# Rescheduling the hand-over from the mixer to the feed-forward: deferred weight splits, shifted row transposes and finer waits on the transposed input

A Trainium2 kernel in raw Bass, reviewed for correctness before it was run.

## The reference

~~~python
import jax, jax.numpy as jnp
from jax import lax
import numpy as np
D_MODEL = 1024
BATCH = 1
SEQ = 2048
DEPTH = 1
MEM_LEN = 256
GLA_HEADS = 4
GLA_DK = D_MODEL // 16
GLA_DV = D_MODEL // 8
GLA_KW = GLA_HEADS * GLA_DK
GLA_WIDTH = GLA_HEADS * GLA_DV
GLA_GATE_RANK = 16
GLA_TAU = 16.0
GLA_CHUNK = 64
CONV_CH = D_MODEL // 4
CONV_WIDTH = 3
XA_HEADS = 4
XA_DH = D_MODEL // 16
XA_WIDTH = XA_HEADS * XA_DH
MIX_WIDTH = GLA_WIDTH + CONV_CH + XA_WIDTH
IN_SIZES = (GLA_KW, GLA_KW, GLA_WIDTH, GLA_WIDTH, GLA_GATE_RANK,
            CONV_CH, CONV_CH, CONV_CH, XA_WIDTH)
IN_COLS = sum(IN_SIZES)
D_FF = 4 * D_MODEL
LN_EPS = 1e-5
RMS_EPS = 1e-6
kernel_name = "hybrid_gla_shortconv_memxattn_deepnorm"
def layer_norm(x, g, b):
    xf = x.astype(jnp.float32)
    mu = jnp.mean(xf, axis=-1, keepdims=True)
    var = jnp.mean(jnp.square(xf - mu), axis=-1, keepdims=True)
    y = (xf - mu) * lax.rsqrt(var + LN_EPS)
    return (y * g.astype(jnp.float32) + b.astype(jnp.float32)).astype(x.dtype)
def rms_norm(x, g):
    xf = x.astype(jnp.float32)
    y = xf * lax.rsqrt(jnp.mean(jnp.square(xf), axis=-1, keepdims=True) + RMS_EPS)
    return y * g.astype(jnp.float32)
def gla_chunked(q, k, v, log_a):
    B, S, H, dk = q.shape
    dv = v.shape[-1]
    C = GLA_CHUNK
    N = S // C
    def to_chunks(t):
        return t.astype(jnp.float32).reshape(B, N, C, H, t.shape[-1]).transpose(1, 0, 3, 2, 4)
    qc, kc, vc, ac = to_chunks(q), to_chunks(k), to_chunks(v), to_chunks(log_a)
    causal = jnp.tril(jnp.ones((C, C), dtype=bool))
    def step(state, inp):
        q_, k_, v_, a_ = inp
        b = jnp.cumsum(a_, axis=2)
        o_inter = jnp.einsum('bhck,bhkv->bhcv', q_ * jnp.exp(b), state)
        diff = b[:, :, :, None, :] - b[:, :, None, :, :]
        decay = jnp.exp(jnp.where(causal[:, :, None], diff, -jnp.inf))
        scores = jnp.einsum('bhik,bhjk,bhijk->bhij', q_, k_, decay)
        o_intra = jnp.einsum('bhij,bhjv->bhiv', scores, v_)
        b_last = b[:, :, -1:, :]
        k_dec = k_ * jnp.exp(b_last - b)
        state = (jnp.exp(b_last[:, :, 0, :])[..., None] * state
                 + jnp.einsum('bhck,bhcv->bhkv', k_dec, v_))
        return state, o_inter + o_intra
    s0 = jnp.zeros((B, H, dk, dv), jnp.float32)
    _, o = lax.scan(step, s0, (qc, kc, vc, ac))
    return o.transpose(1, 0, 3, 2, 4).reshape(B, S, H, dv)
def causal_short_conv(u, w):
    width = w.shape[0]
    S = u.shape[1]
    up = jnp.pad(u, ((0, 0), (width - 1, 0), (0, 0)))
    return sum(up[:, i:i + S, :] * w[i] for i in range(width))
def memory_cross_attention(q, mk, mv):
    s = jnp.einsum('bshd,bmhd->bhsm', q, mk).astype(jnp.float32) * (q.shape[-1] ** -0.5)
    p = jax.nn.softmax(s, axis=-1).astype(mv.dtype)
    return jnp.einsum('bhsm,bmhd->bshd', p, mv)
def hybrid_mixer(h, mem, w_in, w_gate_up, b_gate, conv_w, gla_norm_g, w_mem_kv, w_out):
    B, S, _ = h.shape
    z = h @ w_in
    offsets = [int(o) for o in np.cumsum(IN_SIZES)[:-1]]
    q, k, v, g, a_low, c_b, c_c, c_h, xq = jnp.split(z, offsets, axis=-1)
    q = q.reshape(B, S, GLA_HEADS, GLA_DK) * (GLA_DK ** -0.5)
    k = k.reshape(B, S, GLA_HEADS, GLA_DK)
    v = v.reshape(B, S, GLA_HEADS, GLA_DV)
    log_a = jax.nn.log_sigmoid((a_low @ w_gate_up + b_gate).astype(jnp.float32)) / GLA_TAU
    log_a = log_a.reshape(B, S, GLA_HEADS, GLA_DK)
    o = gla_chunked(q, k, v, log_a)
    o = rms_norm(o, gla_norm_g).astype(h.dtype)
    y_gla = (o * jax.nn.silu(g.reshape(B, S, GLA_HEADS, GLA_DV))).reshape(B, S, GLA_WIDTH)
    y_conv = c_b * causal_short_conv(c_c * c_h, conv_w)
    M = mem.shape[1]
    mk, mv = jnp.split(mem @ w_mem_kv, 2, axis=-1)
    y_xa = memory_cross_attention(xq.reshape(B, S, XA_HEADS, XA_DH),
                                  mk.reshape(B, M, XA_HEADS, XA_DH),
                                  mv.reshape(B, M, XA_HEADS, XA_DH)).reshape(B, S, XA_WIDTH)
    return jnp.concatenate([y_gla, y_conv, y_xa], axis=-1) @ w_out
def setup_inputs(seed: int = 0) -> dict:
    key = jax.random.key(seed)
    ks = jax.random.split(key, 20)
    f32 = jnp.float32
    beta = (8.0 * DEPTH) ** -0.25
    def nrm(k, shape, scale):
        return jax.random.normal(k, shape, f32) * scale
    L = DEPTH
    return {
        "x": jax.random.normal(ks[0], (BATCH, SEQ, D_MODEL), f32),
        "mem": jax.random.normal(ks[1], (BATCH, MEM_LEN, D_MODEL), f32),
        "w_in": nrm(ks[2], (L, D_MODEL, IN_COLS), D_MODEL ** -0.5),
        "w_gate_up": nrm(ks[3], (L, GLA_GATE_RANK, GLA_KW), GLA_GATE_RANK ** -0.5),
        "b_gate": nrm(ks[4], (L, GLA_KW), 0.1),
        "conv_w": nrm(ks[5], (L, CONV_WIDTH, CONV_CH), CONV_WIDTH ** -0.5),
        "gla_norm_g": 1.0 + nrm(ks[6], (L, GLA_DV), 0.02),
        "w_mem_kv": nrm(ks[7], (L, D_MODEL, 2 * XA_WIDTH), D_MODEL ** -0.5),
        "w_out": nrm(ks[8], (L, MIX_WIDTH, D_MODEL), beta * MIX_WIDTH ** -0.5),
        "ln1_g": 1.0 + nrm(ks[9], (L, D_MODEL), 0.02),
        "ln1_b": nrm(ks[10], (L, D_MODEL), 0.02),
        "w_ff1": nrm(ks[11], (L, D_MODEL, D_FF), D_MODEL ** -0.5),
        "w_ff2": nrm(ks[12], (L, D_FF, D_MODEL), beta * D_FF ** -0.5),
        "ln2_g": 1.0 + nrm(ks[13], (L, D_MODEL), 0.02),
        "ln2_b": nrm(ks[14], (L, D_MODEL), 0.02),
    }
def reference(x, mem, w_in, w_gate_up, b_gate, conv_w, gla_norm_g, w_mem_kv, w_out,
              ln1_g, ln1_b, w_ff1, w_ff2, ln2_g, ln2_b):
    alpha = (2.0 * DEPTH) ** 0.25
    for l in range(DEPTH):
        mix = hybrid_mixer(x, mem, w_in[l], w_gate_up[l], b_gate[l], conv_w[l],
                           gla_norm_g[l], w_mem_kv[l], w_out[l])
        x = layer_norm(alpha * x + mix, ln1_g[l], ln1_b[l])
        ff = jnp.square(jax.nn.relu(x @ w_ff1[l])) @ w_ff2[l]
        x = layer_norm(alpha * x + ff, ln2_g[l], ln2_b[l])
    return x
_drawn_inputs = setup_inputs
def setup_inputs(seed=0):
    import zlib
    import numpy as np
    out = dict(_drawn_inputs(seed))
    spreads = {}
    factors = {'b_gate': 6.1,
     'gla_norm_g': 22.899,
     'ln1_g': 2.734,
     'ln1_b': 2.766,
     'ln2_g': 7.522,
     'ln2_b': 7.883,
     'mem': 3.957,
     'w_mem_kv': 3.886}
    for name, (base, spread) in spreads.items():
        noise = np.random.default_rng([zlib.crc32(name.encode()), seed]).standard_normal(out[name].shape)
        drawn = base * np.exp(spread * noise) if base else spread * noise
        out[name] = __import__('jax').numpy.asarray(drawn.astype(out[name].dtype))
    for name, factor in factors.items():
        out[name] = (out[name] * factor).astype(out[name].dtype)
    return out
~~~

## The kernel before

This version passed the check below.

Parts that the change does not touch are left out, as marked.

~~~python
from contextlib import ExitStack
import concourse.bass as bass
from concourse import mybir
F32 = mybir.dt.float32
F32R = mybir.dt.float32r
U8 = mybir.dt.uint8
ALU = mybir.AluOpType
ACT = mybir.ActivationFunctionType
AX_X = mybir.AxisListType.X
P = 128
BLK = 512
CH = 128
NCH = BLK // CH
LEVELS = [1, 2, 4, 8, 16, 32, 64]
DK, DV, HEADS = 64, 128, 4
RANK = 16
LN_EPS, RMS_EPS = 1e-5, 1e-6
ALPHA = 2.0 ** 0.25
TAU = 16.0
RAW = 2
RING = 4
J_OUT_A, J_XQ, J_Q, J_OUT_B, J_K, J_C0, J_H0, J_V = 0, 4, 6, 8, 12, 14, 15, 16
J_B0, J_G0, J_G1, J_C1, J_H1, J_B1, J_G2, J_G3 = range(20, 28)
GATE_TILE = [J_G0, J_G1, J_G2, J_G3]
SC_XT, SC_XA, SC_GLA, SC_USES = 0, 4, 12, 20
OB_XA, OB_GLA, OB_USES = 0, 4, 12
AUX_LOW, AUX_GATE, AUX_GLA, AUX_PAIR, AUX_USES = 0, 1, 3, 7, 17
ACT_STEPS_FIRST, ACT_STEPS = 12, 24
DVE_STEPS_FIRST, DVE_STEPS = 88, 100
K_ORDER = [3, 0, 2, 1]
K_READY = [2, 5, 6, 8]
Y_TILE = [6, 7, 4, 0, 1, 5, 2, 3]
# ... lines 33 to 40 left out
def hybrid_layer(nc, x, mem, w_in, w_gate_up, b_gate, conv_w, gla_norm_g, w_mem_kv, w_out,
                 ln1_g, ln1_b, w_ff1, w_ff2, ln2_g, ln2_b, normed, out):
    S, D = x.shape[1], x.shape[2]
    KT = D // P
    NBLK = S // BLK
    DFF = w_ff1.shape[2]
    M = mem.shape[1]
    HALF = S // 2
    NT = HALF // P
    NFB = DFF // (2 * P)
# ... lines 51 to 58 left out
    COL_Q, COL_V, COL_G = 0, 512, 1024
    COL_LOW = 1536
    COL_B, COL_C, COL_H, COL_XQ = 1552, 1808, 2064, 2320
    SLOT_COL = {J_Q: 0, J_Q + 1: 128, J_K: 256, J_K + 1: 384, J_XQ: COL_XQ, J_XQ + 1: COL_XQ + 128,
                J_C0: COL_C, J_H0: COL_H, J_B0: COL_B, J_C1: COL_C + 128, J_H1: COL_H + 128, J_B1: COL_B + 128,
                J_G0: COL_G, J_G1: COL_G + 128, J_G2: COL_G + 256, J_G3: COL_G + 384}
    def slot_source(j):
        for half, j0 in ((0, J_OUT_A), (1, J_OUT_B)):
            if j0 <= j < j0 + 4:
                k = 2 * K_ORDER[j - j0]
# ... lines 69 to 72 left out
    with ExitStack() as ctx:
        def sb(name, shape, dt=F32):
            return ctx.enter_context(nc.sbuf_tensor(name, shape, dt))
        def sem(name):
            return ctx.enter_context(nc.semaphore(name))
# ... lines 78 to 93 left out
        with ExitStack() as shared:
            def shared_sb(name, shape, dt=F32):
                return shared.enter_context(nc.sbuf_tensor(name, shape, dt))
# ... lines 97 to 152 left out
        main = [ctx.enter_context(nc.psum_tensor(f"main{i}", [P, 512], F32)) for i in range(RING)]
        sc = [ctx.enter_context(nc.psum_tensor(f"sc{i}", [P, 512], F32)) for i in range(2)]
        ob = ctx.enter_context(nc.psum_tensor("ob", [P, 512], F32))
        aux = ctx.enter_context(nc.psum_tensor("aux", [P, 512], F32))
# ... lines 157 to 184 left out
        ff.row_landed, ff.init_step, ff.init_done = sem("row_landed"), sem("init_step"), sem("init_done")
        ff.x_hi_ready, ff.x_lo_ready = sem("x_hi_ready"), sem("x_lo_ready")
        ff.sem, ff.raw, ff.w_hi, ff.w_lo, ff.ident, ff.eps_ln = sem, raw, w_hi, w_lo, ident, eps_ln
        ff.raw_landed, ff.hi_done, ff.lo_done = raw_landed, hi_done, lo_done
# ... lines 189 to 197 left out
        def slot_n(t, j):
            if isinstance(t, int) and t == 0 and j < 8:
                return j
            return 28 * t - 4 + j
        def turn(t, j):
            if isinstance(t, int) and t == 0 and j < 8:
                return j // 4
            return 7 * t - 1 + j // 4
        def raw_turn(t, j):
            if isinstance(t, int) and t == 0 and j < 8:
                return j // RAW
            return (4 // RAW) * (7 * t - 1) + j // RAW
        def following(t, j):
            if isinstance(t, int) and t == 0 and j < 8:
                return 0, j + 8
            return (t, j + 4) if j + 4 < 28 else (t + 1, j + 4 - 28)
# ... lines 214 to 224 left out
        def _(sp):
            def load(t, j, source):
                if not (isinstance(t, int) and slot_n(t, j) < RAW):
                    sp.wait_ge(lo_done, slot_n(t, j) - RAW + 1)
                shape = source.shape
# ... lines 230 to 240 left out
            for i in range(4):
                load(NBLK, i, slot_source(J_OUT_A + i))
            load(NBLK, 4, slot_source(J_OUT_B))
            load(NBLK, 5, slot_source(J_OUT_B + 1))
# ... lines 245 to 252 left out
        def _(pool):
# ... lines 254 to 306 left out
            def decayed_high(t, hp):
                if isinstance(t, int) and t == 0 and hp == 0:
                    pool.wait_ge(const_done, 3)
                else:
# ... lines 311 to 367 left out
        def _(pe):
# ... lines 369 to 390 left out
            def row_piece(t, j0, i, c, a_hi, a_lo, kt0):
# ... lines 392 to 399 left out
                for k in range(2):
                    ins = three(main[c][:, :], a_hi[:, kt0 + k, tok], a_lo[:, kt0 + k, tok], hi[:, k, :],
                                lo[:, k, :], i == 0 and k == 0, i == 3 and k == 1)
                if i == 3:
                    ins.then_inc(main_done, 1)
                elif c == 3:
                    ins.then_inc(row_used, 1)
            def output_piece(t, j0, i, c):
                if j0 == J_OUT_A and c == 0:
                    pe.wait_ge(y_ready, 8 * (t - 1) + K_READY[i])
                row_piece(t, j0, i, c, y_hi, y_lo, 2 * K_ORDER[i])
# ... lines 411 to 477 left out
            def xattn_attend(t, j):
# ... lines 479 to 485 left out
                ins.then_inc(ob_done, 1)
            def mixer_block(t, with_out):
                def x_transposes(j):
                    pe.wait_ge(x_landed[j], 16 * (t + 1))
                    transposes(SC_USES * t + 2 + SC_XT + j, j)
                for j in range(4):
                    x_transposes(j)
                    if with_out:
                        for c in range(4):
                            output_piece(t, J_OUT_A, j, c)
                pe.wait_ge(sc_free[0], SC_USES * t + 2 + 4)
                pe.wait_ge(sc_free[1], SC_USES * t + 2 + 4)
# ... lines 498 to 510 left out
                k_fill = [lambda q=q: column_quarter(t, J_K, q) for q in range(4)]
                if with_out:
                    fill = q_fill + out_fill + k_fill
                    parts = [(fill[6 * j:6 * j + 4], fill[6 * j + 4:6 * j + 6]) for j in range(4)]
# ... lines 515 to 518 left out
                for j in range(4):
                    xattn_score(t, j)
                    for piece in parts[j][0]:
                        piece()
                    xattn_transpose(t, j)
                    for piece in parts[j][1]:
                        piece()
                    xattn_attend(t, j)
                for j in (J_K + 1, J_C0, J_H0) if with_out else (J_H0,):
                    column_tile(t, j)
                for i in range(4):
# ... lines 530 to 571 left out
                    hi = w_hi[:, i, P * k:P * k + P]
                    lo = w_lo[:, i, P * k:P * k + P]
                    ins = three(main[i][:, 0:M], hi, lo, xT_hi[:, k, 0:M], xT_lo[:, k, 0:M], k == 0, k == KT - 1)
                ins.then_inc(main_done, 1)
            for i in range(2):
                pe.wait_ge(lo_done, 3 + i)
                for m in range(2):
                    for k in range(4):
                        tok = slice(P * m, P * m + P)
                        ins = three(main[2 + m][:, 0:256], xT_hi[:, 4 * i + k, tok], xT_lo[:, 4 * i + k, tok],
                                    w_hi[:, 2 + i, 256 * k:256 * k + 256], w_lo[:, 2 + i, 256 * k:256 * k + 256],
                                    i == 0 and k == 0, i == 1 and k == 3)
                    if i == 1:
                        ins.then_inc(main_done, 1)
            pe.wait_ge(const_done, 2)
            pe.wait_ge(low_split, 1)
            mixer_block(0, False)
            with pe.Fori(1, NBLK) as t:
                mixer_block(t, True)
            pe.wait_ge(sc_free[0], SC_USES * NBLK + 2)
            pe.wait_ge(sc_free[1], SC_USES * NBLK + 2)
            pe.wait_ge(ob_free, OB_USES * NBLK)
            pe.wait_ge(aux_free, AUX_USES * NBLK)
            for piece in range(32):
                half, i, c = piece // 16, piece // 4 % 4, piece % 4
                if half == 0 and c == 0:
                    pe.wait_ge(y_ready, 8 * (NBLK - 1) + K_READY[i])
                row_piece(NBLK, 4 * half, i, c, y_hi, y_lo, 2 * K_ORDER[i])
                if 8 <= piece < 24:
                    transpose_rows(pe, ff, 0, piece - 8)
        def reuse(eng, t, j):
            if isinstance(t, int) and t == 0 and j < 16:
                if 4 <= j < 8:
                    eng.wait_ge(main_done, j - 3 if j < 6 else 4)
                elif j >= 12:
                    eng.wait_ge(main_done, slot_n(0, j - 8) + 1)
                return
            p = j - 4
            group = {0: 0, 8: 1, 16: 2}.get(p - p % 4)
            if isinstance(t, int) and t == NBLK and p >= 4:
                group = 1
            if p < 0 or group is None or p % 4 == 3:
                eng.wait_ge(main_done, slot_n(t, p) + 1)
            else:
                eng.wait_ge(row_used, 9 * t - 6 + 3 * group + p % 4 + 1)
        @block.scalar
        def _(act):
            def split(t, j):
                act.wait_ge(raw_landed[j % RAW], 16 * (raw_turn(t, j) + 1))
                reuse(act, t, j)
                act.activation(w_hi[:, j % RING, :], raw[:, j % RAW, :], ACT.Copy).then_inc(hi_done, 1)
            def next_split(t, j):
                split(*following(t, j))
            def tile_done(t, j):
                act.wait_ge(main_done, slot_n(t, j) + 1)
            def xT_part(n, uses, b, j):
                act.wait_ge(sc_done[b], uses + 1)
                act.activation(xT_hi[:, 4 * b:4 * b + 4, P * j:P * j + P],
                               sc[b][:, :].rearrange("p (k n) -> p k n", k=4), ACT.Copy).then_inc(xt_hi_done, 1)
            def gate_in(t, i):
                if i < 2 and isinstance(t, int) and t == 0:
                    act.wait_ge(const_done, 3)
                    return
# ... lines 635 to 639 left out
            def y_part(t, i):
                if i < 2:
                    if not (isinstance(t, int) and t == 0):
                        tile_done(t, J_OUT_B + 3)
                    src = xy_raw[:, i, :]
# ... lines 645 to 699 left out
                buf = gin[:, use % 2, :]
                steps.mark(act.activation(buf, main[GATE_TILE[g] % 4][:, :], ACT.Exp, scale=-1.0))
                steps.settle()
                steps.mark(act.activation(buf, buf, ACT.Ln, bias=ones[:, 0:1]))
                steps.settle()
                act.activation(buf, buf, ACT.Exp, scale=-1.0).then_inc(gin_ready, 1)
            def conv_c(t, ch):
                j = (J_C0, J_C1)[ch]
                tile_done(t, j)
                gate_in(t, 3 * ch)
                act.activation(gin[:, ch, :], main[j % 4][:, :], ACT.Copy).then_inc(main_free[j % 4], 1)
            def copy_tile(t, j, dst, scale=1.0):
                tile_done(t, j)
                act.activation(dst, main[j % 4][:, :], ACT.Copy, scale=scale).then_inc(main_free[j % 4], 1)
            def normalise(t, c, steps):
                act.wait_ge(ln_stats, 4 * (t - 1) + c + 1)
                steps.mark(act.activation(rstd[:, c:c + 1], mvar[:, c, 1:2], ACT.Ln, bias=eps_ln[:, :]))
                steps.settle()
                steps.mark(act.activation(rstd[:, c:c + 1], rstd[:, c:c + 1], ACT.Exp, scale=-0.5))
                steps.settle()
                steps.mark(act.activation(nmean[:, c:c + 1], nmean[:, c:c + 1], ACT.Copy, scale=rstd[:, c:c + 1]))
                steps.settle()
                act.activation(rows[:, c, :], rows[:, c, :], ACT.Identity, scale=rstd[:, c:c + 1],
                               bias=nmean[:, c:c + 1]).then_inc(ln_out, 1)
            def mixer_block(t, with_out, steps):
                for j in range(4):
                    for b in range(2):
                        xT_part(8 * t + 4 + 2 * j + b, SC_USES * t + 2 + SC_XT + j, b, j)
                    if with_out and j > 0:
                        next_split(t, J_OUT_A + j - 1)
                    elif not with_out and j in (1, 2):
                        split(0, J_Q + j - 1)
                if with_out:
                    next_split(t, J_OUT_A + 3)
                act.wait_ge(aux_done, AUX_USES * t + AUX_LOW + 1)
                act.wait_ge(y_ready, 8 * t)
                act.activation(lowT, aux[0:2 * RANK, :], ACT.Copy).then_inc(aux_free, 1)
                for i in range(2):
                    copy_tile(t, J_XQ + i, xqT[:, i, :], DK ** -0.5)
                    gate_copy(t, i, steps)
                    next_split(t, J_XQ + i)
                copy_tile(t, J_Q, qT[:, 0, :], DK ** -0.5)
                next_split(t, J_Q)
                for j in range(4):
                    act.wait_ge(xmax_ready, 4 * t + j + 1)
                    for e in range(2):
                        act.wait_ge(sc_done[e], SC_USES * t + 2 + SC_XA + 2 * j + 1)
                        for i in range(2):
                            ins = act.activation(xp[:, 2 * i + e, :], sc[e][:, M * i:M * i + M], ACT.Exp,
                                                 bias=xnmax[:, 2 * e + i:2 * e + i + 1],
                                                 accum_out=xsum[:, 2 * i + e:2 * i + e + 1])
                        ins.then_inc(sc_free[e], 1)
                    act.wait_ge(sc_done[0], SC_USES * t + 2 + SC_XA + 2 * j + 2)
                    act.activation(xpT[:, 0, :], sc[0][:, :], ACT.Copy).then_inc(sc_free[0], 1)
                    if j == 0:
                        copy_tile(t, J_Q + 1, qT[:, 1, :], DK ** -0.5)
                        next_split(t, J_Q + 1)
                    elif with_out:
                        next_split(t, J_OUT_B + j - 1)
                    elif j >= 2:
# ... lines 760 to 764 left out
                    for e in range(2):
# ... lines 766 to 770 left out
                        else:
                            ins.then_inc(ob_free, 1)
                if with_out:
                    next_split(t, J_OUT_B + 3)
                    copy_tile(t, J_K, kT[:, 0, :])
                    next_split(t, J_K)
                y_part(t, 0)
                y_part(t, 1)
                if with_out:
                    copy_tile(t, J_K + 1, kT[:, 1, :])
                    next_split(t, J_K + 1)
                conv_c(t, 0)
                next_split(t, J_C0)
                next_split(t, J_H0)
                if with_out:
                    for c in range(4):
                        normalise(t, c, steps)
# ... lines 788 to 797 left out
                sigmoid(t, 0, steps)
                copy_o(t, 0, 3)
                next_split(t, J_G0)
                square(t, 0)
                exponentials(t, 1)
                inverse_rms(t, 0, 0)
                sigmoid(t, 1, steps)
                next_split(t, J_G1)
                y_part(t, 2)
                inverse_rms(t, 0, 1)
                next_split(t, J_C1)
                copy_k_dec(t, 1)
                y_part(t, 3)
                conv_c(t, 1)
                y_part(t, 4)
                copy_o(t, 1, 0)
                next_split(t, J_H1)
                copy_o(t, 1, 1)
                next_split(t, J_B1)
                copy_o(t, 1, 2)
                sigmoid(t, 2, steps)
                next_split(t, J_G2)
                copy_o(t, 1, 3)
                square(t, 1)
                inverse_rms(t, 1, 0)
                inverse_rms(t, 1, 1)
                y_part(t, 5)
                sigmoid(t, 3, steps)
                next_split(t, J_G3)
                y_part(t, 6)
                y_part(t, 7)
            nc.scalar.preload_act_table_set("natural_log_exp_and_others")
            split(0, 0)
            split(0, 1)
            for m in range(2):
                for b in range(2):
                    xT_part(0, m, b, m)
            split(0, 2)
            split(0, 3)
            act.wait_ge(small_landed, 16 * 7)
            act.activation(low[:, :, 0:RANK], low_raw, ACT.Copy).then_inc(low_hi_done, 1)
            for i in range(4):
                act.wait_ge(main_done, i + 1)
                if i < 2:
                    act.activation(mkT[:, i, :], main[i][:, 0:M], ACT.Copy).then_inc(main_free[i], 1)
                    split(0, 4 + i)
                else:
                    act.activation(mv[:, i - 2, :], main[i][:, 0:256], ACT.Copy).then_inc(main_free[i], 1)
            act.wait_ge(const_done, 2)
            steps = Steps(act, act_step, 0)
            mixer_block(0, False, steps)
            assert steps.count == ACT_STEPS_FIRST, steps.count
            with act.Fori(1, NBLK) as t:
                steps = Steps(act, act_step, ACT_STEPS_FIRST + ACT_STEPS * (t - 1))
                mixer_block(t, True, steps)
                assert steps.count == ACT_STEPS, steps.count
            steps = Steps(act, act_step, ACT_STEPS_FIRST + ACT_STEPS * (NBLK - 1))
            act.wait_ge(ff.col_landed, 32)
            split(NBLK, 4)
            for i in range(4):
                split(NBLK, 5 + i)
                for k in range(4):
                    x_high(act, ff, 0, 4 * i + k)
            for i in range(9, 12):
                split(NBLK, i)
            for c in range(4):
                normalise(NBLK, c, steps)
        @block.vector
        def _(dve):
            def split(t, j):
                dve.wait_ge(hi_done, slot_n(t, j) + 1)
                dve.tensor_tensor(w_lo[:, j % RING, :], raw[:, j % RAW, :], w_hi[:, j % RING, :].bitcast(F32),
                                  ALU.subtract).then_inc(lo_done, 1)
            def next_split(t, j):
                split(*following(t, j))
            def tile_done(t, j):
                dve.wait_ge(main_done, slot_n(t, j) + 1)
            def xT_part(n, b, j):
                dve.wait_ge(xt_hi_done, n + 1)
                dst = (slice(None), slice(4 * b, 4 * b + 4), slice(P * j, P * j + P))
                dve.tensor_tensor(xT_lo[dst], sc[b][:, :].rearrange("p (k n) -> p k n", k=4), xT_hi[dst].bitcast(F32),
                                  ALU.subtract).then_inc(sc_free[b], 1)
            def log_decays(t, hp, steps):
                dve.wait_ge(soft_ready, 2 * t + hp + 1)
                steps.mark(dve.scalar_tensor_tensor(out=gate[:, hp, :], in0=gate[:, hp, :], scalar=0.0,
                                                    in1=rr[:, hp, :], op0=ALU.min, op1=ALU.subtract))
                steps.settle()
# ... lines 885 to 923 left out
            def mask_scores(t, hp, c, steps):
                use = SC_USES * t + 2 + SC_GLA + 4 * hp + c + 1
                if isinstance(t, int) and t == 0 and hp == 0 and c == 0:
                    dve.wait_ge(const_done, 3)
                dve.wait_ge(sc_done[1], use)
# ... lines 929 to 1008 left out
            def statistics(t, j0, c, steps):
                dve.wait_ge(main_free[c], turn(t, j0) + 1)
                for i in range(2):
                    steps.mark(dve.bn_stats(stats[:, c, i, :], rows[:, c, 512 * i:512 * i + 512]))
                steps.settle()
                dve.nop(nofuse=True)
                steps.mark(dve.bn_aggr(mvar[:, c, :], stats[:, c, :, :]))
                steps.settle()
                dve.tensor_scalar(nmean[:, c:c + 1], mvar[:, c, 0:1], -1.0, None, ALU.mult).then_inc(ln_stats, 1)
            def softmax_max(t, j, steps):
                for e in range(2):
                    dve.wait_ge(sc_done[e], SC_USES * t + 2 + SC_XA + 2 * j + 1)
                    steps.mark(dve.tensor_reduce(xmax[:, 2 * e:2 * e + 2],
                                                 sc[e][:, :].rearrange("p (i m) -> p i m", i=2), AX_X, ALU.max))
                steps.settle()
                dve.tensor_scalar(xnmax[:, :], xmax[:, :], -1.0, None, ALU.mult).then_inc(xmax_ready, 1)
            def softmax_norm(t, j, steps):
                for e in range(2):
                    dve.wait_ge(sc_free[e], SC_USES * t + 2 + SC_XA + 2 * j + 1)
                steps.mark(dve.reciprocal(xrec[:, :], xsum[:, :]))
                steps.settle()
                for h in range(4):
                    ins = dve.tensor_scalar(xp[:, h, :], xp[:, h, :], xrec[:, h:h + 1], None, ALU.mult)
                ins.then_inc(xp_ready, 1)
            def mixer_block(t, with_out, steps):
                for j in range(4):
                    for b in range(2):
                        xT_part(8 * t + 4 + 2 * j + b, b, j)
                    if with_out and j > 0:
                        next_split(t, J_OUT_A + j - 1)
                    elif not with_out and j in (1, 2):
                        split(0, J_Q + j - 1)
                if with_out:
                    next_split(t, J_OUT_A + 3)
                    for c in range(4):
                        output_tile(t, J_OUT_A, 0, c)
                for i in range(2):
                    next_split(t, J_XQ + i)
                    log_decays(t, i, steps)
                for j in range(4):
                    softmax_max(t, j, steps)
                    if j == 0:
                        exponents_q(t, 0)
                    if j == 3 and with_out:
                        output_tile(t, J_OUT_B, 1, 0)
                        output_tile(t, J_OUT_B, 1, 1)
                    softmax_norm(t, j, steps)
                    if j == 0:
                        next_split(t, J_Q)
                    if j == 3 and with_out:
                        output_tile(t, J_OUT_B, 1, 2)
                        output_tile(t, J_OUT_B, 1, 3)
                    dve.wait_ge(sc_done[1], SC_USES * t + 2 + SC_XA + 2 * j + 2)
                    dve.tensor_copy(xpT[:, 1, :], sc[1][:, :]).then_inc(sc_free[1], 1)
                    if j == 0:
                        exponents_k(t, 0)
                        next_split(t, J_Q + 1)
                    elif with_out:
                        next_split(t, J_OUT_B + j - 1)
                    elif j >= 2:
                        next_split(t, J_K + j - 2)
                if with_out:
                    next_split(t, J_OUT_B + 3)
                decayed(t, 0)
                if with_out:
                    next_split(t, J_K)
                    next_split(t, J_K + 1)
# ... lines 1076 to 1079 left out
                next_split(t, J_H0)
                if with_out:
                    statistics(t, J_OUT_B, 2, steps)
                    statistics(t, J_OUT_B, 3, steps)
# ... lines 1084 to 1097 left out
                exponents_k(t, 1)
                next_split(t, J_B0)
                decayed(t, 1)
                next_split(t, J_G0)
                next_split(t, J_G1)
                mask_scores(t, 1, 0, steps)
                normalise_o(t, 0)
                gated(t, 0)
                silu(t, 1)
                gated(t, 1)
                update_state(t, 1, 0)
                mask_scores(t, 1, 1, steps)
                next_split(t, J_C1)
                conv_input(t, 1, J_H1, steps)
                update_state(t, 1, 1)
                mask_scores(t, 1, 2, steps)
                next_split(t, J_H1)
                update_state(t, 1, 2)
                mask_scores(t, 1, 3, steps)
                conv(t, 1, J_B1, steps)
                update_state(t, 1, 3)
                next_split(t, J_B1)
                silu(t, 2)
                next_split(t, J_G2)
                normalise_o(t, 1)
                gated(t, 2)
                silu(t, 3)
                gated(t, 3)
                next_split(t, J_G3)
            dve.memset(q_lev[:, :, 1, :], 0.0)
            dve.memset(k_lev[:, :, :], 0.0)
            dve.memset(state[:, :, :, :], 0.0)
            dve.memset(u[:, :, :], 0.0)
            for e in range(2):
                for h in range(2):
                    dve.memset(head_sum[64 * e:64 * e + 64, h:h + 1], float(e == h))
            split(0, 0)
            split(0, 1)
            for m in range(2):
                for b in range(2):
                    xT_part(2 * m + b, b, m)
            split(0, 2)
            split(0, 3)
            dve.wait_ge(low_hi_done, 1)
            dve.tensor_tensor(low[:, :, RANK:2 * RANK], low_raw, low[:, :, 0:RANK].bitcast(F32), ALU.subtract
                              ).then_inc(low_split, 1)
            split(0, 4)
            split(0, 5)
            dve.wait_ge(const_done, 2)
            steps = Steps(dve, dve_step, 0)
            mixer_block(0, False, steps)
            assert steps.count == DVE_STEPS_FIRST, steps.count
            with dve.Fori(1, NBLK) as t:
                steps = Steps(dve, dve_step, DVE_STEPS_FIRST + DVE_STEPS * (t - 1))
                mixer_block(t, True, steps)
                assert steps.count == DVE_STEPS, steps.count
            steps = Steps(dve, dve_step, DVE_STEPS_FIRST + DVE_STEPS * (NBLK - 1))
            split(NBLK, 4)
            for i in range(4):
                split(NBLK, 5 + i)
                for k in range(4):
                    if i == 1:
                        output_tile(NBLK, 0, 0, k)
                    x_low(dve, ff, 0, 4 * i + k)
            split(NBLK, 9)
            split(NBLK, 10)
            for c in range(4):
                output_tile(NBLK, 4, 1, c)
            split(NBLK, 11)
            for c in range(4):
                statistics(NBLK, 4, c, steps)
        feed_forward(nc, block, ff, w1_v, w2_rows, out_rows, KT, HALF, NT, NFB)
def transpose_rows(pe, ff, hf, i):
    group, k = i // 8, i % 8
    pe.wait_ge(ff.fm_free[i % 4], 4 * hf + i // 4)
    for c in range(4):
        if k == 0:
            pe.wait_ge(ff.n_landed[hf][4 * group + c], 16)
        ins = pe.transpose(ff.fm[i % 4][:, P * c:P * c + P], ff.acc[hf][:, 4 * group + c, P * k:P * k + P],
                           ff.ident[:, :])
    ins.then_inc(ff.fm_done, 1)
def transposes_before(hf, i):
    return 80 * hf + i
def x_high(act, ff, hf, i):
    group, k = i // 8, i % 8
    act.wait_ge(ff.fm_done, transposes_before(hf, i) + 1)
    if i >= 2:
        act.wait_ge(ff.x_lo_ready, 16 * hf + i - 1)
    act.activation(ff.relu[:, i % 2, :], ff.fm[i % 4][:, :], ACT.Identity, scale=ff.g1_col[:, k:k + 1],
                   bias=ff.b1_col[:, k:k + 1]).then_inc(ff.fm_free[i % 4], 1)
# ... lines 1188 to 1190 left out
def x_low(dve, ff, hf, i):
# ... lines 1192 to 1194 left out
    dve.tensor_tensor(ff.xT_lo[:, k, tok], ff.relu[:, i % 2, :], ff.xT_hi[:, k, tok].bitcast(F32), ALU.subtract
                      ).then_inc(ff.x_lo_ready, 1)
def init_rows(pool, ff, hf):
    rows = ff.acc[hf]
# ... lines 1199 to 1212 left out
def feed_forward(nc, block, ff, w1_v, w2_rows, out_rows, KT, HALF, NT, NFB):
# ... lines 1214 to 1218 left out
    raw_landed, hi_done, lo_done, fm_done = ff.raw_landed, ff.hi_done, ff.lo_done, ff.fm_done
    row_landed, init_done, x_lo_ready = ff.row_landed, ff.init_done, ff.x_lo_ready
    fo_done = sem("fo_done")
    fo_free = [sem(f"fo_free{i}") for i in range(4)]
# ... lines 1223 to 1238 left out
    POOL_TAIL = 4
# ... lines 1240 to 1255 left out
        for i, c in enumerate(range(POOL_TAIL, NT)):
            sp.wait_ge(tail_ready, i + 1)
            sp.dma_start(out_rows[HALF + P * c:HALF + P * c + P, :], acc[1][:, c, :]).then_inc(tail_stored, 16)
        sp.wait_ge(tail_stored, 16 * (NT - POOL_TAIL))
    @block.gpsimd
    def _(pool):
        init_rows(pool, ff, 1)
        for hf in range(2):
            for c in range(NT if hf == 0 else POOL_TAIL):
                pool.wait_ge(ln_out, NT * hf + c + 1)
                pool.tensor_tensor(acc[hf][:, c, :], acc[hf][:, c, :], g2_row[:, :], ALU.mult
                                   ).then_inc(scale_step, 1)
                pool.wait_ge(scale_step, NT * hf + c + 1)
                pool.tensor_tensor(acc[hf][:, c, :], acc[hf][:, c, :], b2_row[:, :], ALU.add
                                   ).then_inc(out_ready, 1)
                pool.wait_ge(out_ready, NT * hf + c + 1)
                pool.dma_start(out_rows[HALF * hf + P * c:HALF * hf + P * c + P, :], acc[hf][:, c, :]
                               ).then_inc(out_stored[c], 16)
        for c in range(NT):
            pool.wait_ge(out_stored[c], 32 if c < POOL_TAIL else 16)
    @block.tensor
    def _(pe):
        three = three_products(pe)
        def hidden(hf, fb):
            for i in range(4):
                f, sb_ = i % 2, i // 2
                if i < 2:
                    pe.wait_ge(lo_done, slot_n(hf, fb, f) + 1)
                pe.wait_ge(hraw_ready, h_n(hf, fb, 0))
                tok = slice(512 * sb_, 512 * sb_ + 512)
                for k in range(KT):
                    col = slice(P * k, P * k + P)
                    ins = three(fm[i][:, :], w_hi[:, f, col], w_lo[:, f, col], xT_hi[:, k, tok], xT_lo[:, k, tok],
                                k == 0, k == KT - 1)
                ins.then_inc(fm_done, 1)
        def project(hf, fb, i):
            c, d = i // 2, i % 2
            if i == 0:
                pe.wait_ge(lo_done, slot_n(hf, fb, 3) + 1)
            if i % 8 == 0:
                pe.wait_ge(h_lo_ready, h_n(hf, fb, 2 + i // 4))
            if isinstance(fb, int) and hf == 0 and fb == 0 and i < 4:
                pe.wait_ge(ff.main_free[i], ff.first_slot // 4)
            pe.wait_ge(fo_free[i % 4], 4 * NFB * hf + 4 * fb + i // 4)
            tok = slice(P * c, P * c + P)
            for f in range(2):
                ins = three(fo[i % 4][:, :], h_hi[:, f, tok], h_lo[:, f, tok],
                            w_hi[:, 2 + f, 512 * d:512 * d + 512], w_lo[:, 2 + f, 512 * d:512 * d + 512],
                            f == 0, f == 1)
            ins.then_inc(fo_done, 1)
        def both(hf, fb):
            hidden(hf, fb)
            for i in range(16):
                project(hf, fb, i)
        pe.wait_ge(x_lo_ready, 16)
        both(0, 0)
        with pe.Fori(1, NFB - 1) as fb:
            both(0, fb)
        hidden(0, NFB - 1)
        for i in range(16):
            project(0, NFB - 1, i)
            if i == 0:
                pe.wait_ge(hraw_ready, h_n(1, 0, 0))
            transpose_rows(pe, ff, 1, i)
        pe.wait_ge(x_lo_ready, 32)
        both(1, 0)
        with pe.Fori(1, NFB) as fb:
            both(1, fb)
    @block.scalar
    def _(act):
        def split(hf, fb, s):
            act.wait_ge(raw_landed[s % 2], 16 * (ff.first_slot // 2 + 2 * NFB * hf + 2 * fb + s // 2 + 1))
            if s < 2 and isinstance(fb, int) and fb == 0:
                act.wait_ge(fm_done, fm_n(0, NFB - 1, s + 3))
            elif s < 2:
                act.wait_ge(fm_done, fm_n(hf, fb - 1, s + 3))
            else:
                act.wait_ge(fo_done, fo_n(hf, fb, 0))
            act.activation(w_hi[:, s, :], raw[:, s % 2, :], ACT.Copy).then_inc(hi_done, 1)
        def hidden(hf, fb):
            for i in range(4):
                f, sb_ = i % 2, i // 2
                act.wait_ge(fm_done, fm_n(hf, fb, i) + 1)
                act.activation(relu[:, i % 2, :], fm[i][:, :], ACT.Relu).then_inc(relu_ready, 1)
                act.wait_ge(hraw_ready, h_n(hf, fb, i) + 1)
                act.activation(h_hi[:, f, 512 * sb_:512 * sb_ + 512], h_raw[:, i % 2, :], ACT.Copy
                               ).then_inc(h_hi_ready, 1)
        def normalise(hf, c):
            act.wait_ge(ln_stats, NT * hf + c + 1)
            act.activation(rstd[:, c:c + 1], mvar[:, c, 1:2], ACT.Ln, bias=eps_ln[:, :]).then_inc(ln_step, 1)
            act.wait_ge(ln_step, 3 * (NT * hf + c) + 1)
            act.activation(rstd[:, c:c + 1], rstd[:, c:c + 1], ACT.Exp, scale=-0.5).then_inc(ln_step, 1)
            act.wait_ge(ln_step, 3 * (NT * hf + c) + 2)
# ... lines 1349 to 1353 left out
        def block_but_last(hf, fb):
            if not (isinstance(fb, int) and hf == 0):
                split(hf, fb, 2)
                split(hf, fb, 3)
# ... lines 1358 to 1379 left out
    def _(dve):
# ... lines 1381 to 1384 left out
        def hidden_tile(hf, fb, i):
            f, sb_ = i % 2, i // 2
            tok = slice(512 * sb_, 512 * sb_ + 512)
            dve.wait_ge(relu_ready, h_n(hf, fb, i) + 1)
            if not (isinstance(fb, int) and hf == 0 and fb == 0 and i < 2):
                dve.wait_ge(h_lo_ready, h_n(hf, fb, i) - 1)
            dve.scalar_tensor_tensor(out=h_raw[:, i % 2, :], in0=fm[i][:, :], scalar=0.0,
# ... lines 1392 to 1396 left out
        def add(hf, fb, i):
            c, d = i // 2, i % 2
            dve.wait_ge(fo_done, fo_n(hf, fb, i) + 1)
            if isinstance(fb, int) and fb == 0 and d == 0:
                dve.wait_ge(init_done, NT * hf + c + 1)
            dst = acc[hf][:, c, 512 * d:512 * d + 512]
# ... lines 1403 to 1412 left out
        def block_but_last(hf, fb):
            if not (isinstance(fb, int) and hf == 0):
                split(hf, fb, 2)
                split(hf, fb, 3)
            for i in range(4):
                hidden_tile(hf, fb, i)
                if hf == 1 and isinstance(fb, int):
                    statistics(0, 2 * i)
                    statistics(0, 2 * i + 1)
# ... lines 1422 to 1451 left out
_INS = ["x", "mem", "w_in", "w_gate_up", "b_gate", "conv_w", "gla_norm_g", "w_mem_kv", "w_out",
        "ln1_g", "ln1_b", "w_ff1", "w_ff2", "ln2_g", "ln2_b"]
def kernel(**inputs):
# ... lines 1455 to 1461 left out
    for name in _INS:
        a = _np.ascontiguousarray(inputs[name])
        arrays[f"in_{name}_dram"] = a
        args.append(nc.dram_tensor(f"in_{name}_dram", a.shape, _mybir.dt.from_np(a.dtype), kind="ExternalInput").ap())
    B, S, D = inputs["x"].shape
    args.append(nc.dram_tensor("normed_dram", (S, D), _mybir.dt.float32, kind="Internal").ap())
    args.append(nc.dram_tensor("out_0_dram", (B, S, D), _mybir.dt.float32, kind="ExternalOutput").ap())
# ... lines 1469 to 1472 left out
~~~

## The change

The split of the fourth output-projection slot moves out of the busy end of each mixer block, so the last y parts finish sooner. It now runs after the first x transposes of the next block, and at the head of the tail after the last block. The feed-forward row transposes start two pieces later in the tail. The first hidden matmuls of each half wait only for the 512 tokens they read, so they can start while the second group of transposed tokens is still being split.

~~~diff
--- before.py
+++ after.py
@@ -596,10 +596,10 @@
                 half, i, c = piece // 16, piece // 4 % 4, piece % 4
                 if half == 0 and c == 0:
                     pe.wait_ge(y_ready, 8 * (NBLK - 1) + K_READY[i])
                 row_piece(NBLK, 4 * half, i, c, y_hi, y_lo, 2 * K_ORDER[i])
-                if 8 <= piece < 24:
-                    transpose_rows(pe, ff, 0, piece - 8)
+                if 10 <= piece < 26:
+                    transpose_rows(pe, ff, 0, piece - 10)
         def reuse(eng, t, j):
             if isinstance(t, int) and t == 0 and j < 16:
                 if 4 <= j < 8:
                     eng.wait_ge(main_done, j - 3 if j < 6 else 4)
@@ -724,8 +724,10 @@
             def mixer_block(t, with_out, steps):
                 for j in range(4):
                     for b in range(2):
                         xT_part(8 * t + 4 + 2 * j + b, SC_USES * t + 2 + SC_XT + j, b, j)
+                    if with_out and j == 0:
+                        split(t, J_OUT_A + 3)
                     if with_out and j > 0:
                         next_split(t, J_OUT_A + j - 1)
                     elif not with_out and j in (1, 2):
                         split(0, J_Q + j - 1)
@@ -822,9 +824,8 @@
                 inverse_rms(t, 1, 0)
                 inverse_rms(t, 1, 1)
                 y_part(t, 5)
                 sigmoid(t, 3, steps)
-                next_split(t, J_G3)
                 y_part(t, 6)
                 y_part(t, 7)
             nc.scalar.preload_act_table_set("natural_log_exp_and_others")
             split(0, 0)
@@ -852,8 +853,9 @@
                 mixer_block(t, True, steps)
                 assert steps.count == ACT_STEPS, steps.count
             steps = Steps(act, act_step, ACT_STEPS_FIRST + ACT_STEPS * (NBLK - 1))
             act.wait_ge(ff.col_landed, 32)
+            split(NBLK, 3)
             split(NBLK, 4)
             for i in range(4):
                 split(NBLK, 5 + i)
                 for k in range(4):
@@ -1033,8 +1035,10 @@
             def mixer_block(t, with_out, steps):
                 for j in range(4):
                     for b in range(2):
                         xT_part(8 * t + 4 + 2 * j + b, b, j)
+                    if with_out and j == 0:
+                        split(t, J_OUT_A + 3)
                     if with_out and j > 0:
                         next_split(t, J_OUT_A + j - 1)
                     elif not with_out and j in (1, 2):
                         split(0, J_Q + j - 1)
@@ -1122,9 +1126,8 @@
                 normalise_o(t, 1)
                 gated(t, 2)
                 silu(t, 3)
                 gated(t, 3)
-                next_split(t, J_G3)
             dve.memset(q_lev[:, :, 1, :], 0.0)
             dve.memset(k_lev[:, :, :], 0.0)
             dve.memset(state[:, :, :, :], 0.0)
             dve.memset(u[:, :, :], 0.0)
@@ -1151,8 +1154,9 @@
                 steps = Steps(dve, dve_step, DVE_STEPS_FIRST + DVE_STEPS * (t - 1))
                 mixer_block(t, True, steps)
                 assert steps.count == DVE_STEPS, steps.count
             steps = Steps(dve, dve_step, DVE_STEPS_FIRST + DVE_STEPS * (NBLK - 1))
+            split(NBLK, 3)
             split(NBLK, 4)
             for i in range(4):
                 split(NBLK, 5 + i)
                 for k in range(4):
@@ -1280,8 +1284,10 @@
             for i in range(4):
                 f, sb_ = i % 2, i // 2
                 if i < 2:
                     pe.wait_ge(lo_done, slot_n(hf, fb, f) + 1)
+                if isinstance(fb, int) and f == 0:
+                    pe.wait_ge(x_lo_ready, 16 * hf + 8 * sb_ + 8)
                 pe.wait_ge(hraw_ready, h_n(hf, fb, 0))
                 tok = slice(512 * sb_, 512 * sb_ + 512)
                 for k in range(KT):
                     col = slice(P * k, P * k + P)
@@ -1306,9 +1312,8 @@
         def both(hf, fb):
             hidden(hf, fb)
             for i in range(16):
                 project(hf, fb, i)
-        pe.wait_ge(x_lo_ready, 16)
         both(0, 0)
         with pe.Fori(1, NFB - 1) as fb:
             both(0, fb)
         hidden(0, NFB - 1)
@@ -1316,9 +1321,8 @@
             project(0, NFB - 1, i)
             if i == 0:
                 pe.wait_ge(hraw_ready, h_n(1, 0, 0))
             transpose_rows(pe, ff, 1, i)
-        pe.wait_ge(x_lo_ready, 32)
         both(1, 0)
         with pe.Fori(1, NFB) as fb:
             both(1, fb)
     @block.scalar
~~~

## The check

The check is the build for the chip, then a run in the instruction-level simulator with its race detector on. The run must end, and the outputs must be finite and agree with the reference within bounds. The ways it can end:

A. it passes
B. a data race: two accesses to the same memory (SBUF, PSUM or DRAM) that nothing orders, a PSUM bank conflict among them
C. a semaphore race: a wait that different increments can meet, or an increment or clear that is not ordered with a wait and can change what the wait sees
D. deadlock or hang: instructions wait on each other for ever, whether the build finds the cycle, the simulator stops, or the run times out
E. NaN or inf turns up in an output or on the way
F. wrong values: finite, but they differ from the reference by more than the check allows
G. a read of memory that was never written or still holds another tile's data, or an access out of bounds
H. the build refuses the kernel: no space, an operand or instruction that the hardware rules do not allow, or a check of the builder such as low-precision accumulation
I. the chip stops the program with an error

## The review, before the run

Sizes: NBLK = 4, 28 slots per block, RING = 4, RAW = 2. The first feed-forward slot is `slot_n(4, 8)` = 116.

**Split order in the loop.** `next_split(t, J_G3)` was `split(t+1, 3)`. It now runs in block t+1 after both `xT_part`s of j = 0 and before `next_split(t, 0)`, which is slot 4. `hi_done` and `lo_done` therefore still rise in slot order on both engines.
- `reuse(act, t, 3)` has p = -1 and waits `main_done >= 28t-4`, which is J_G3 of the previous block. PE is already past it.
- PE needs slot 3 only at output piece i = 3, after x_transposes(3). ACT and DVE reach the split after j = 0. There is no cycle here.
- No `Steps` marks move, so the ACT_STEPS and DVE_STEPS asserts hold.

**Tail, transposes at pieces 10..25.**
- Transpose 4 (piece 14) needs x_high(0), which follows split 5 (`row_used` after piece 7).
- Piece 19 needs main[3] freed by `output_tile(..., 3)`. On DVE that follows x_low(6), hence transpose 6 at piece 16.
- Piece 18 likewise needs transpose 5 at piece 15.
- Split 8 follows x_high(11), hence transpose 11 at piece 21, and `row_used` after piece 19.

All of these come earlier in PE order, so the shift is safe.

**Tail, `split(NBLK, 3)` after `act.wait_ge(ff.col_landed, 32)`.** SP's `load(NBLK, 5)` waits `lo_done >= 112`, which is exactly slot 3's split. If the column loads are issued on SP after `load(NBLK, 5)`, ACT waits for columns that SP cannot issue, and the run hangs. That part of SP is not shown. Before the change, slot 3 was split ahead of this wait, so the order did not matter.

**Finer `x_lo_ready` wait, as to operands.** i = 0,1 read tokens 0..511, which are x_low 0..7, and wait 16·hf+8. i = 2,3 read the other group and wait 16·hf+16. xT_hi and xT_lo are covered.

**Finer wait, as to PSUM.** This is the least trusted place. The old `pe.wait_ge(x_lo_ready, 16)` also ensured that every x_high had finished reading `fm`. The transposes write `ff.fm[i % 4]` and the hidden matmuls write `fm[i]`, so the banks are the same.

Before writing fm[0], `hidden(0, 0)` i = 0 now waits for three things:
- `lo_done >= 117`, slot 8. DVE issues `split(NBLK, 5 + i)` at i = 3 before x_low(12..15), and ACT issues its half before x_high(12).
- `x_lo_ready >= 8`, which covers x_low(7).
- `hraw_ready >= h_n(0,0,0)`, which is 0 and already met.

x_high(12) reads fm[0] with `act.activation(ff.relu[:, i % 2, :], ff.fm[i % 4][:, :], ...)`. It comes after ACT's split of slot 8. PE waits on its `fm_free[0]` increment only inside `transpose_rows`, and the next such wait is in half 1. Transpose 15 proves only x_high(11). Nothing visible in pieces 26..31 waits for x_high(12).

So PE's `start` matmul into fm[0] and ACT's read of fm[0] have no happens-before edge. PE program order covers only transpose 12 itself. The six intervening pieces make real overlap unlikely, but they are delay and not order.

i = 1 is safe: slot 9's `lo_done` follows x_low(15) on DVE. i = 2,3 wait for 16. Half 1 has the same shape with x_high(1, 12), where the order depends on unshown splits.

The Trainium skill's PSUM page says the chip does not arbitrate a TensorE write against a ScalarE read of one bank and quadrant; it reports a collision.

**Relu buffer.** ACT's `hidden` overwrites relu after the tail `normalise`. That waits for DVE `statistics`, which come after x_low(15). Safe.

**main/fo.** The first four projects still wait `ff.main_free[i]`. Safe.

**Numerics, shapes, space.** No operand, dtype or allocation changes.

The missing order on fm[0] follows from shown lines. The hang depends on where the columns are loaded, and it would come first if it exists.

A 8%, B 51%, C 2%, D 34%, E 1%, F 2%, G 1%, H 0.5%, I 0.5%

Forecast: B

## The result

The version failed with a data race.

~~~text
PsumBankConflict: PSUM bank conflict (core 0): PE WRITE(sc0) and the earlier Activation READ(sc0) both use PSUM bank 4, partitions 0-31, and nothing orders them: the earlier instruction is Activation instruction #675 and engine PE is only synchronized with Activation instructions through #674. Two engines may not access one 2048-byte PSUM bank within the same 32-partition quadrant at the same time, reads included and whether or not their bytes overlap (here partitions 0-127 on Activation and 0-127 on PE): the bank is one single-ported RAM per partition and the hardware does not arbitrate. On trn2 the NEFF runs to completion and NRT reports TRAINIUM_NC_ERROR_TYPE_PSUM_COLLISION (NRT_EXEC_COMPLETED_WITH_ERR, code 1004), a colliding read can return corrupted data and a colliding Activation or DVE write is mostly dropped; measured for every pairing of a PE write, an Activation read or write and a DVE read or write in one block, clean across quadrants and across banks. Order the two with a semaphore wait, or put them on different banks. (neuron-cc's scheduler fences such pairs, in a pass concourse does not run; Tile serializes the accesses to each PSUM bank.)
Prior Instruction I-4414 : ACT Activation wait:S[x_lo_ready]>=11 out=[dt.float32@relu_set:[[1024, 128], [1, 512]]] in=[dt.float32@sc0_set:[[512, 128], [1, 512]], dt.float32@b1_col_set+4:[[8, 128], [1, 1]], dt.float32@g1_col_set+4:[[8, 128], [1, 1]], 0] func=ActivationFunctionType.Identity  update:S[fm_free0]++1
Current Instruction I-6224 :  PE Matmult wait:S[hraw_ready]>=0 out=[dt.float32@sc0_set:[[512, 128], [1, 512]]] in=[dt.float32r@f_xT_lo_set:[[8192, 128], [1, 512]], dt.float32r@w_hi_set:[[4096, 128], [1, 128]]] start_tensor_calc=True stop_tensor_calc=False tile_size=(128, 128) tile_position=(0, 0) 
~~~

## The repair

A later version passed the same check. Against the failing version:

~~~diff
--- before.py
+++ after.py
@@ -1279,19 +1279,20 @@
             pool.wait_ge(out_stored[c], 32 if c < POOL_TAIL else 16)
     @block.tensor
     def _(pe):
         three = three_products(pe)
         def hidden(hf, fb):
             for i in range(4):
                 f, sb_ = i % 2, i // 2
                 if i < 2:
                     pe.wait_ge(lo_done, slot_n(hf, fb, f) + 1)
-                if isinstance(fb, int) and f == 0:
+                if isinstance(fb, int):
+                    pe.wait_ge(ff.fm_free[i], 4 * hf + 4)
                     pe.wait_ge(x_lo_ready, 16 * hf + 8 * sb_ + 8)
                 pe.wait_ge(hraw_ready, h_n(hf, fb, 0))
                 tok = slice(512 * sb_, 512 * sb_ + 512)
                 for k in range(KT):
                     col = slice(P * k, P * k + P)
                     ins = three(fm[i][:, :], w_hi[:, f, col], w_lo[:, f, col], xT_hi[:, k, tok], xT_lo[:, k, tok],
                                 k == 0, k == KT - 1)
                 ins.then_inc(fm_done, 1)
         def project(hf, fb, i):
@@ -1334,18 +1335,20 @@
             elif s < 2:
                 act.wait_ge(fm_done, fm_n(hf, fb - 1, s + 3))
             else:
                 act.wait_ge(fo_done, fo_n(hf, fb, 0))
             act.activation(w_hi[:, s, :], raw[:, s % 2, :], ACT.Copy).then_inc(hi_done, 1)
         def hidden(hf, fb):
             for i in range(4):
                 f, sb_ = i % 2, i // 2
                 act.wait_ge(fm_done, fm_n(hf, fb, i) + 1)
+                if isinstance(fb, int) and i < 2:
+                    act.wait_ge(x_lo_ready, 16 * hf + 15 + i)
                 act.activation(relu[:, i % 2, :], fm[i][:, :], ACT.Relu).then_inc(relu_ready, 1)
                 act.wait_ge(hraw_ready, h_n(hf, fb, i) + 1)
                 act.activation(h_hi[:, f, 512 * sb_:512 * sb_ + 512], h_raw[:, i % 2, :], ACT.Copy
                                ).then_inc(h_hi_ready, 1)
         def normalise(hf, c):
             act.wait_ge(ln_stats, NT * hf + c + 1)
             act.activation(rstd[:, c:c + 1], mvar[:, c, 1:2], ACT.Ln, bias=eps_ln[:, :]).then_inc(ln_step, 1)
             act.wait_ge(ln_step, 3 * (NT * hf + c) + 1)
             act.activation(rstd[:, c:c + 1], rstd[:, c:c + 1], ACT.Exp, scale=-0.5).then_inc(ln_step, 1)
~~~

## Which parts matter

Each of these was run through the same check:

- only the part of the repair at lines 1288 to 1288 (from `if isinstance(fb, int) and f == 0:`) of the failing version: failed with a data race ("RaceCondition: Single-core race (core 0) / WRITE(relu) without proper synchronization with prior op READ(relu) which is DVE instruction #1625, but this WRITE is only synchronized with DVE instructions through #1623. / Prior Instruction I-8204 : DVE TensorTensor wait:S[x_hi_ready]>=31 out=[dt.float32r@f_xT_lo_set+6656:[[8192, 128], [1, 512]]] in=[dt.float32@relu_set:[[1024, 128], [1, 512]], dt.float32@f_xT_hi_set+6656:[[8192, 128], [1, 512]]] op=AluOpType.subtract  update:S[x_lo_ready]++1")
- only the part of the repair at lines 1343 to 1343 (from `act.activation(relu[:, i % 2, :], fm[i][:, :], ACT.Relu).then_inc(relu`) of the failing version: failed with a data race, as before

## Why

**The lines.** The change removed `pe.wait_ge(x_lo_ready, 16)` before `both(0, 0)` and `pe.wait_ge(x_lo_ready, 32)` before `both(1, 0)`. In their place `hidden` waits `x_lo_ready >= 16 * hf + 8 * sb_ + 8`. That count covers the tokens each matmul reads as an operand. The removed waits also covered the reuse of two buffers, and the new count for the first token group does not.

**The PSUM conflict.** The earlier instruction waits `x_lo_ready>=11` and increments `fm_free0`. In `x_high` the wait is `16 * hf + i - 1`, so this is hf = 0, i = 12. It reads `ff.fm[12 % 4]`, which is fm[0] and appears in the message as sc0. Its column k = 12 % 8 = 4 matches the offset `b1_col_set+4`.

The later instruction is the first matmul of `hidden(0, 0)` with i = 0: it starts an accumulation into sc0 from `xT_lo` and waits `hraw_ready>=0`. Before it, `hidden` makes PE wait for three things:
- `x_lo_ready >= 8` proves x_low up to 7.
- `hraw_ready >= 0` proves nothing.
- `lo_done` for the first feed-forward slot proves DVE's `split(NBLK, 8)`, hence ACT's `split(NBLK, 8)`.

In ACT's tail loop that split is `split(NBLK, 5 + i)` with i = 3, and x_high(12) is the next call. This fits "Activation instruction #675 and engine PE is only synchronized with Activation instructions through #674". With the old count of 16, x_low(15) came first, and every x_high read of `fm` came before it.

**The relu buffer.** `x_high` writes `relu[:, i % 2, :]`, `x_low` reads it, and ACT's `hidden` writes it again. The old waits ordered that through PE and `fm_done`. In half 0 the order survives, because ACT's tail `normalise` waits for DVE statistics that follow x_low(15). Half 1 does not have that help.

The run with only the PE part of the repair reports this second race. Its DVE instruction waits `x_hi_ready>=31` and writes `xT_lo` from offset 6656 = 6·1024 + 512, which is k = 6 in the second token group: x_low(1, 14), reading `relu[:, 0, :]`. The conflicting write is not printed. By the code it is i = 0 of `hidden(1, 0)`, because i = 2 follows PE's wait for 32.

**The repair.**
- `pe.wait_ge(ff.fm_free[i], 4 * hf + 4)` removes the reported conflict. Each half increments each `fm_free[i]` four times, so the count means that every x_high read of that bank in that half is over.
- `act.wait_ge(x_lo_ready, 16 * hf + 15 + i)` for i = 0, 1 removes the relu race. It waits for x_low(14) before relu 0 is overwritten and x_low(15) before relu 1.

Both are real orderings and together cure the fault. The runs show that neither part is enough: the PE part alone fails on relu, and the ACT part alone fails with a data race as before. Widening the `x_lo_ready` wait from `f == 0` to every i adds no order, since i = 1 and i = 3 repeat the count that the previous i waited for. By the code, the `fm_free` waits at i = 2, 3 also add nothing beyond `x_lo_ready >= 16 * hf + 16`.

The moved splits and the shift to `10 <= piece < 26` stay in the passing version, so with the repair in place they break nothing in this check.

**Not settled.** No run shows whether fm[0] or fm[1] was also unordered in half 1 of the failing version. Putting the two coarse waits back should also cure both races, at the cost of the overlap (not run).

## On a chip

Yes, if the two meet in time: the Trainium skill's PSUM page says a TensorE write against a ScalarE read in one bank and quadrant is not arbitrated, ends the run with status 1004 and can return wrong data to the reader. By the code, a matmul that came first would also overwrite the transpose before x_high(12) had read it. No run shown measures whether the timing on a chip would bring them together.

## The review in hindsight

The forecast was B, and it named the bank and both instructions. The deciding step was to ask what the old wait ordered besides operands: "The old `pe.wait_ge(x_lo_ready, 16)` also ensured that every x_high had finished reading `fm`." Listing the three remaining waits then left x_high(12) uncovered, as the message says.

There are two flaws. "Relu buffer. ACT's `hidden` overwrites relu after the tail `normalise`... Safe." closes half 0 only. That `normalise` stands before the feed-forward, while the removed `pe.wait_ge(x_lo_ready, 32)` guarded the same buffer in half 1. The PE-only run failed exactly there.

"The six intervening pieces make real overlap unlikely" is also too sure. PE is held by `lo_done` of slot 8, and x_high(12) directly follows ACT's split of that slot. If that slot comes late, the pieces give no delay at all.

The feared hang on `ff.col_landed` did not happen: the repaired version keeps that order and passes.

## What to carry to other kernels

When a coarse wait is narrowed to what an instruction reads, list everything the old wait also ordered: banks about to be overwritten, and scratch buffers that another engine reuses further down the chain. For each, check that some wait still covers the last reader on every engine, with the count for that trip. Check each half or phase separately, since an unrelated wait may cover the first and not the second. After one race is cured, look for a second that lost the same protection.
